# A change to a kernel

A Trainium2 kernel in raw Bass. Each change is traced through the code before it is run; then its result is given, and at the end why.

## The inputs

From the reference program:

~~~python
D_MODEL = 1024
BATCH = 1
SEQ = 1024
DEPTH = 1
N_META = 16
BLOCK = 128
SB_HEADS = 8
SB_HEAD_DIM = 64
SB_WIDTH = SB_HEADS * SB_HEAD_DIM
HG_HEADS = 4
HG_EXPAND = 128
HG_HEAD_DIM = 128
HG_F_WIDTH = HG_HEADS * HG_EXPAND
HG_WIDTH = HG_HEADS * HG_HEAD_DIM
MIX_WIDTH = SB_WIDTH + HG_WIDTH
IN_WIDTH = 3 * SB_WIDTH + 2 * HG_F_WIDTH + 2 * HG_WIDTH
D_FF = -(-8 * D_MODEL // (3 * 256)) * 256
RMS_EPS = 1e-6
kernel_name = "hymba_stickbreak_hgrn2_hybrid"
_drawn_inputs = setup_inputs
def setup_inputs(seed: int = 0) -> dict:
    key = jax.random.key(seed)
    ks = jax.random.split(key, 16)
    f32 = jnp.float32
    nrm = lambda k, shape, s: jax.random.normal(k, shape, f32) * s
    return {
        "x": nrm(ks[0], (BATCH, SEQ, D_MODEL), 1.0),
        "meta_tokens": nrm(ks[1], (N_META, D_MODEL), 1.0),
        "norm1_g": 1.0 + nrm(ks[2], (DEPTH, D_MODEL), 0.02),
        "w_in": nrm(ks[3], (DEPTH, D_MODEL, IN_WIDTH), D_MODEL ** -0.5),
        "sb_norm_g": 1.0 + nrm(ks[4], (DEPTH, SB_WIDTH), 0.02),
        "hg_norm_g": 1.0 + nrm(ks[5], (DEPTH, HG_WIDTH), 0.02),
        "hg_lb_logits": nrm(ks[6], (DEPTH + 1, HG_F_WIDTH), 0.5),
        "w_out": nrm(ks[7], (DEPTH, MIX_WIDTH, D_MODEL), MIX_WIDTH ** -0.5),
        "norm2_g": 1.0 + nrm(ks[8], (DEPTH, D_MODEL), 0.02),
        "w_gate": nrm(ks[9], (DEPTH, D_MODEL, D_FF), D_MODEL ** -0.5),
        "w_up": nrm(ks[10], (DEPTH, D_MODEL, D_FF), D_MODEL ** -0.5),
        "w_down": nrm(ks[11], (DEPTH, D_FF, D_MODEL), D_FF ** -0.5),
        "final_norm_g": 1.0 + nrm(ks[12], (D_MODEL,), 0.02),
    }
def setup_inputs(seed=0):
    import zlib
    import numpy as np
    out = dict(_drawn_inputs(seed))
    spreads = {}
    factors = {'sb_norm_g': 4.888, 'hg_norm_g': 7.726, 'norm2_g': 4.975, 'final_norm_g': 2.889}
    for name, (base, spread) in spreads.items():
        noise = np.random.default_rng([zlib.crc32(name.encode()), seed]).standard_normal(out[name].shape)
        drawn = base * np.exp(spread * noise) if base else spread * noise
        out[name] = __import__('jax').numpy.asarray(drawn.astype(out[name].dtype))
    for name, factor in factors.items():
        out[name] = (out[name] * factor).astype(out[name].dtype)
    return out
~~~

## The kernel

This version passes the check below. Parts that the changes do not touch are left out, as marked.

~~~python
import concourse.bass as bass
from concourse import mybir
from contextlib import ExitStack
F32 = mybir.dt.float32
F32R = mybir.dt.float32r
BF16 = mybir.dt.bfloat16
I32 = mybir.dt.int32
ALU = mybir.AluOpType
ACT = mybir.ActivationFunctionType
P = 128
D = 1024
SEQ = 1024
META = 16
L = SEQ + META
KT = D // P
TT = SEQ // P
SB_HEADS, SB_DIM = 8, 64
HG_HEADS, HG_DIM = 4, 128
SB_WIDTH = SB_HEADS * SB_DIM
HG_WIDTH = HG_HEADS * HG_DIM
SBQ, SBK, SBV, HGQ, HGF, HGI, HGG = (512 * n for n in range(7))
D_FF = -(-8 * D // (3 * 256)) * 256
FG = D_FF // 256
EPS = 1e-6
SB_SCALE = SB_DIM ** -0.5
MASKED = -1e30
CW = 256
CHUNK = KT * CW
HALF = 512
UNIT = 4
LEVELS = [1, 2, 4, 8, 16, 32, 64]
class Signal:
    def __init__(self, sem, credit=0):
        self.sem, self.credit = sem, credit
    def done(self, n):
        return n + self.credit
    def free(self, n):
        return n
CUTS = {0: [0, 144], 1: [0, 272], 2: [0, 400], 3: [0, 272, 528], 4: [0, 272, 656], 5: [0, 400, 784],
        6: [0, 400, 912], 7: [0, 272, 656, 1040]}
PIECES = []
# ... lines 42 to 45 left out
OFFSETS = {1: L - 272, 2: 512}
def place_of(n):
    _, b, lo, hi, _, _ = PIECES[n]
    off = OFFSETS.get(b, 0)
    return slice(off + lo, off + hi)
def last_user(n):
    here = place_of(n)
    users = [m for m in range(n) if PIECES[m][5] == PIECES[n][5] and PIECES[m][:2] != PIECES[n][:2] and
             place_of(m).start <= here.stop and here.start <= place_of(m).stop]
    return users[-1] if users else None
PER_PAIR = len(PIECES) // 4
def key_tiles(lo, hi):
    tiles = [(META + P * j, j) for j in range(TT) if lo <= META + P * j < hi]
    return tiles + ([(0, TT)] if lo == 0 else [])
def last_piece(row):
    return max(n for n, pc in enumerate(PIECES) if pc[0] * TT + pc[1] == row)
HALF_ENDS = [last_piece(TT * (e // 2) + 4 * (e % 2) + 3) for e in range(8)]
HEAD_USES = ["a0", "a1", "a2", "b0", "b1", "b2", "bt0", "bt1", "bm", "q0", "q1", "g0", "g1"]
PAIR_USES = HEAD_USES[:11]
NEXT_USES = ["a0", "a1", "a2", "q0", "b0", "b1", "b2", "bt0", "bt1", "bm", "q1"]
LATE_USES = ["a0", "a1", "a2", "q0", "b0", "b1", "b2", "bt0", "bm", "q1", "bt1"]
THIRDS = [slice(0, 352), slice(352, 704), slice(704, L)]
FIRST_USES = ["a0", "b0", "a1", "b1", "a2", "b2"] + HEAD_USES[6:]
USES = [(j, u) for j in range(8) for u in (FIRST_USES if j == 0 else HEAD_USES if j < 4 else
                                 PAIR_USES if j == 4 else NEXT_USES if j == 5 else LATE_USES)]
USE = {ju: n for n, ju in enumerate(USES)}
CHUNKS = []
# ... lines 73 to 79 left out
CHUNK_NO = {c[0]: n for n, c in enumerate(CHUNKS)}
CHUNK_NO["O", 2], CHUNK_NO["O", 3] = len(CHUNKS), len(CHUNKS) + 1
FIRST_FILL = {2: ["b0.0"], 3: ["b0.1"], 4: ["b1.0"], 6: ["b1.1"], 7: ["b2.0"], 8: ["b2.1"], 9: ["bt0"],
              10: ["bt1", "bm"], 12: ["q1.0"], 13: ["q1.1"]}
LATER_FILL = {2: ["a0.0"], 3: ["a0.1"], 4: ["a1.0"], 5: ["a1.1"], 6: ["a2.0"], 7: ["a2.1"], 8: ["q0.0"], 9: ["q0.1"],
              10: ["b0.0", "b0.1"], 11: ["b1.0", "b1.1"], 12: ["b2.0", "b2.1"], 13: ["bt0", "bm"],
              14: ["q1.0"], 15: ["q1.1"], 16: ["bt1"]}
FILL = {}
# ... lines 88 to 90 left out
SUMS_AT = {n + 4 - e % 2: e for e, n in enumerate(HALF_ENDS[:7])}
SPREAD_AT = {n + 2: e for n, e in SUMS_AT.items()}
def hybrid_layer(nc, x, meta, norm1_g, w_in, sb_g, hg_g, lb_logits, w_out, norm2_g,
# ... lines 94 to 101 left out
    with ctx:
        def sb(name, shape, dt=F32, stack=ctx):
            return stack.enter_context(nc.sbuf_tensor(name, shape, dt))
        def signal(name, credit=0):
            return Signal(ctx.enter_context(nc.semaphore(name)), credit)
        ident = sb("ident", [P, P])
# ... lines 108 to 131 left out
        U = UNIT * P
# ... lines 133 to 161 left out
                probs = sb("probs", [P, 2, 2, L], stack=at)
                probs_t = sb("probs_t", [P, 2, HALF], stack=at)
# ... lines 164 to 175 left out
        ps = ctx.enter_context(nc.psum_tensor("ps", [P, 8 * HALF], F32))
        def bank(n, w=HALF, rows=P):
            return ps[0:rows, n * HALF:n * HALF + w]
        X_PARTS = [slice(0, HALF), slice(HALF, SEQ)]
        TOKEN_TILES = [slice(t * P, (t + 1) * P) for t in range(TT)]
        META_COLS = slice(SEQ, L)
        MIX_HG = SB_WIDTH // P
        KEY_HALVES = [slice(0, P // 2), slice(P // 2, P)]
        QUARTERS = [slice(32 * i, 32 * i + 32) for i in range(4)]
        UNITS = [(h, half) for h in range(HG_HEADS) for half in range(2)]
        slots = [(w_hi[:, 0], w_lo[:, 0]), (w_hi[:, 1], w_lo[:, 1]), (d_hi[:], d_lo[:])]
        def out_bank(c, t):
            return 4 + t % (2 if c == 3 else 4)
        def ffn_tile(n, first=False):
            if first:
                return (n % 2, n // 2) + ((6, 4), (7, 5), (0, 1), (2, 3))[n]
            return n // 2, n % 2, 2 * (n % 2), 2 * (n % 2) + 1
        def ffn_slot(c, first=False):
            return slots[{"g": 2, "u": 0, "d": 1}[c] if not first else {"g": 0, "u": 1}[c]]
        def turned_group(weights, tile, cols, psum, a_hi=act_hi, a_lo=act_lo, steps=range(KT)):
            for k in steps:
                c = slice(k * CW + tile * P, k * CW + tile * P + P)
                wh, wl, ah, al = weights[0][:, c], weights[1][:, c], a_hi[:, k, cols], a_lo[:, k, cols]
                nc.tensor.matmul(psum, wh, ah, start=k == 0, stop=False)
                nc.tensor.matmul(psum, wh, al, start=False, stop=False)
                last = nc.tensor.matmul(psum, wl, ah, start=False, stop=k == KT - 1)
            return last
        def natural_group(slot, cols, psum, order=range(KT), before_last=None):
            for n, k in enumerate(order):
                if n == KT - 1 and before_last:
                    before_last()
                c = slice(k * CW, (k + 1) * CW)
                wh, wl, ah, al = w_hi[:, slot, c], w_lo[:, slot, c], tok_hi[:, k, cols], tok_lo[:, k, cols]
                nc.tensor.matmul(psum, ah, wh, start=n == 0, stop=False)
                nc.tensor.matmul(psum, ah, wl, start=False, stop=False)
                last = nc.tensor.matmul(psum, al, wh, start=False, stop=n == KT - 1)
            return last
# ... lines 213 to 234 left out
        scanned, w_done = signal("scanned"), signal("w_done")
        t_done = signal("t_done")
        pt_first, pt_second = signal("pt_first"), signal("pt_second")
# ... lines 238 to 257 left out
        class Norm:
            def __init__(self, name, src, dst, square, a_hi, a_lo):
                self.a_hi, self.a_lo = a_hi, a_lo
                self.src, self.dst, self.square = src, dst, square
                self.summed, self.rooted = signal(name + "_summed"), signal(name + "_rooted")
                self.inverted, self.normed = signal(name + "_inverted"), signal(name + "_normed", 2)
                self.turned = signal(name + "_turned", 2)
                self.hi, self.lo = signal(name + "_hi"), signal(name + "_lo", 4)
            def cols(self, t, rows):
                return META_COLS if rows == META else bass.ts(t, P)
            def stats(self, act, t, s, rows=P):
                act.wait_ge(self.normed.sem, self.normed.free(t + 1))
                nc.scalar.activation(self.square[0:rows, s], self.src(t, s, rows), ACT.Square,
                                     accum_out=ssq[0:rows, s:s + 1]).then_inc(self.summed.sem, 1)
                act.wait_ge(self.summed.sem, self.summed.done(t + 1))
                nc.scalar.activation(std[0:rows, s:s + 1], ssq[0:rows, s:s + 1], ACT.Sqrt,
                                     scale=1.0 / D, bias=eps[0:rows]).then_inc(self.rooted.sem, 1)
            def high(self, act, t, s, rows=P):
                act.wait_ge(self.turned.sem, self.turned.done(t + 1))
                for b in range(2):
                    src = bank(2 * s + b).rearrange("p (k t) -> p k t", k=4)[:, :, 0:rows]
                    nc.scalar.activation(self.a_hi[:, 4 * b:4 * b + 4, self.cols(t, rows)], src, ACT.Copy)\
                        .then_inc(self.hi.sem, 1)
            def scale(self, dve, t, s, rows=P):
                dve.wait_ge(self.rooted.sem, self.rooted.done(t + 1))
                nc.vector.reciprocal(rstd[0:rows, s:s + 1], std[0:rows, s:s + 1]).then_inc(self.inverted.sem, 1)
                dve.wait_ge(self.inverted.sem, self.inverted.done(t + 1))
                dve.wait_ge(self.turned.sem, self.turned.free(t + 1))
                nc.vector.scalar_tensor_tensor(self.dst[0:rows, s], self.src(t, s, rows), rstd[0:rows, s:s + 1],
                                               gain[0:rows], ALU.mult, ALU.mult).then_inc(self.normed.sem, 1)
            def low(self, dve, t, s, rows=P):
                for b in range(2):
                    dve.wait_ge(self.hi.sem, self.hi.done(2 * t + b + 1))
                    src = bank(2 * s + b).rearrange("p (k t) -> p k t", k=4)[:, :, 0:rows]
                    c = self.cols(t, rows)
                    nc.vector.tensor_tensor(self.a_lo[:, 4 * b:4 * b + 4, c], src,
                                            self.a_hi[:, 4 * b:4 * b + 4, c].bitcast(F32),
                                            ALU.subtract).then_inc(self.lo.sem, 1)
            def transposes(self, pe, t, s, rows=P):
                pe.wait_ge(self.normed.sem, self.normed.done(t + 1))
                pe.wait_ge(self.lo.sem, self.lo.free(2 * t + 2))
                for k in range(KT):
                    last = nc.tensor.transpose(bank(2 * s + k // 4)[:, (k % 4) * P:(k % 4) * P + rows],
                                               self.dst[0:rows, s, k * P:(k + 1) * P], ident[0:rows, 0:rows])
                last.then_inc(self.turned.sem, 1)
        def rows_of(t):
            return P if t < TT else META
        n1 = Norm("n1", lambda t, s, rows: x_in[:, t, :] if t < TT else x_meta[:], x_norm, x_sq, act_hi, act_lo)
        n2 = Norm("n2", lambda t, s, rows: h_res[:, t, :], h_norm, h_sq, tok_hi, tok_lo)
        def load_chunk(sp, name):
# ... lines 308 to 320 left out
            for d, src in parts:
                sp.dma_start(d, src).then_inc(w_came.sem, 16 if len(parts) == 2 else 32)
        CHUNK_HALVES = [slice(0, CHUNK // 2), slice(CHUNK // 2, CHUNK)]
        def copy_part(name, c):
            return nc.scalar.activation(w_hi[:, slot_of(name), c], w_raw[:, c], ACT.Copy)
        def high_chunk(act, name, free=None, part=None):
            n = CHUNK_NO[name]
            act.wait_ge(w_came.sem, w_came.done(32 * (n + 1)))
            if free is None and n < len(CHUNKS) and CHUNKS[n][2] is not None:
                free = (p_done, CHUNKS[n][2] + 1)
            if free:
                act.wait_ge(free[0].sem, free[0].done(free[1]))
            last = copy_part(name, slice(0, CHUNK) if part is None else CHUNK_HALVES[part])
            if part != 0:
                last.then_inc(w_high.sem, 1)
        def low_chunk(dve, name, part=None):
            n, s = CHUNK_NO[name], slot_of(name)
            c = slice(0, CHUNK) if part is None else CHUNK_HALVES[part]
            dve.wait_ge(w_high.sem, w_high.done(n + 1))
            last = nc.vector.tensor_tensor(w_lo[:, s, c], w_raw[:, c], w_hi[:, s, c].bitcast(F32), ALU.subtract)
            if part != 0:
                last.then_inc(w_low.sem, 1)
        def slot_of(name):
            return name[1] % 2 if name[0] == "O" else "AB".index(name[0])
        def bank_of(n):
            return (5, 7)[n % 2] if USES[n][0] < 5 else 7
# ... lines 347 to 411 left out
        def right(ap, h):
            return ap.rearrange("p (b two j) -> p b two j", two=2, j=h)[:, :, 1, :]
# ... lines 414 to 442 left out
        def unit_growth(pe, n):
            head, half = UNITS[n]
            pe.wait_ge(k_nat.sem, k_nat.done(n + 1))
            for c in range(UNIT):
                a = (UNIT * half + c) * P
                last = nc.tensor.matmul(bank(6)[:, c * P:(c + 1) * P], kd_nat[:, c * P:(c + 1) * P],
                                        bv[:, head % 2, a:a + P], start=True, stop=True)
            last.then_inc(grown.sem, 1)
        def unit_outputs(pe, n):
            head, half = UNITS[n]
            pe.wait_ge(placed.sem, placed.done(12 * n + 12))
            pe.wait_ge(advanced.sem, advanced.done(4 * n + 3))
            for c in range(UNIT):
                cc, a = slice(c * P, (c + 1) * P), (UNIT * half + c) * P
                nc.tensor.matmul(bank(0)[:, cc], bv[:, head % 2, a:a + P], scores[:, cc], start=True, stop=False)
                last = nc.tensor.matmul(bank(0)[:, cc], state[:, c], qd[128][:, cc], start=False, stop=True)
            last.then_inc(o_done.sem, 1)
        def unit_sums(pe, n):
            pe.wait_ge(h_square.sem, h_square.done(n + 1))
            for c in range(UNIT):
                for rows in QUARTERS:
                    last = nc.tensor.matmul(bank(4)[rows, 2 * P + c:2 * P + c + 1],
                                            (kd_nat, scores)[n % 2][:, c * P + rows.start:c * P + rows.stop],
                                            ones[:, 0:1], start=True, stop=True)
            last.then_inc(h_sum.sem, 1)
        def unit_spread(pe, n):
            pe.wait_ge(h_wide.sem, h_wide.done(n + 1))
            for c in range(UNIT):
                last = nc.tensor.transpose(bank(1 + n % 2)[:, c * P:(c + 1) * P],
                                           (kd_nat, scores)[n % 2][:, c * P:(c + 1) * P], ident[:])
            last.then_inc(h_spread.sem, 1)
        def meta_transpose(pe, head):
            pe.wait_ge(meta_k.sem, meta_k.done(2 * head + 2))
            if head:
                pe.wait_ge(advanced.sem, advanced.done(8 * head))
            nc.tensor.transpose(bank(6, P, META), meta_decay[:, META:], ident[:]).then_inc(meta_turned.sem, 1)
        def meta_growth(pe, head):
            pe.wait_ge(meta_nat.sem, meta_nat.done(head + 1))
            nc.tensor.matmul(bank(6, P), meta_rows[:], bv_meta[0:META, head % 2],
                             start=True, stop=True).then_inc(meta_grown.sem, 1)
        def recurrence_tensor(pe):
# ... lines 484 to 522 left out
        def recurrence_scalar(act):
            def keys(n):
                act.wait_ge(k_turned.sem, k_turned.done(n + 1))
                if n:
                    act.wait_ge(h_sum.sem, h_sum.done(n))
                    if n % 2 == 0:
                        act.wait_ge(h_spread.sem, h_spread.done(n - 1))
                nc.scalar.activation(kd_nat[:], bank(6), ACT.Copy).then_inc(k_nat.sem, 1)
            def outputs(n):
                head, half = UNITS[n]
                act.wait_ge(o_done.sem, o_done.done(n + 1))
                act.wait_ge(grown.sem, grown.done(n + 1))
                nc.scalar.activation((kd_nat, scores)[n % 2][:], bank(0), ACT.Square).then_inc(h_square.sem, 1)
                nc.scalar.activation(mixed[:, MIX_HG + head, X_PARTS[half]], bank(0), ACT.Copy)\
                    .then_inc(o_evac.sem, 1)
            def roots(n):
                act.wait_ge(h_sum.sem, h_sum.done(n + 1))
                if n >= 2:
                    act.wait_ge(h_inv.sem, h_inv.done(n - 1))
                nc.scalar.activation(root[:, 4 * (n % 2):4 * (n % 2) + 4], bank(4)[:, 2 * P:2 * P + 4], ACT.Sqrt,
                                     scale=1.0 / HG_DIM, bias=eps).then_inc(h_root.sem, 1)
            for h in range(-1, HG_HEADS):
# ... lines 545 to 565 left out
                if j < HG_HEADS:
                    act.wait_ge(meta_turned.sem, meta_turned.done(j + 1))
                    nc.scalar.activation(meta_rows[:], bank(6, P, META), ACT.Copy).then_inc(meta_nat.sem, 1)
                    evacuate(act, j, "g0")
                else:
# ... lines 571 to 578 left out
        def tree_steps(dve, n):
            head, half = UNITS[n]
            cols = X_PARTS[half]
            q, f, k = bq[:, head % 2, cols], bf[:, head % 2, cols], bk[:, head % 2, cols]
            def stage(ins, m):
                ins.then_inc(tree.sem, 1)
                dve.wait_ge(tree.sem, tree.done(8 * n + m))
            def side(ap, h, right_):
                return ap.rearrange("p (b two j) -> p b two j", two=2, j=h)[:, :, right_, :]
            def next_total(h):
                if h == P // 2:
                    return nc.vector.tensor_tensor(total[:], fac[h][:, :, 1], fac[h][:, :, 2], ALU.mult)
                s4 = fac[h][:].rearrange("p (b l) e -> p b l e", l=2)
                return nc.vector.tensor_tensor(fac[2 * h][:, :, 1:3], s4[:, :, :, 1], s4[:, :, :, 2], ALU.mult)
            if n:
                dve.wait_ge(placed.sem, placed.done(12 * n))
# ... lines 595 to 601 left out
            stage(next_total(2), 2)
            for m, h in enumerate(LEVELS[1:]):
                if h == P // 2 and n:
                    dve.wait_ge(o_done.sem, o_done.done(n))
# ... lines 606 to 616 left out
        def recurrence_vector(dve):
            def place(n):
# ... lines 619 to 622 left out
                if half == 0 and n:
                    dve.wait_ge(h_spread.sem, h_spread.done(n))
                nc.vector.tensor_tensor(scores[:].rearrange("p (c t) -> p c t", c=UNIT),
                                        bank(0).rearrange("p (c t) -> p c t", c=UNIT),
                                        ident[:].unsqueeze(1).to_broadcast([P, UNIT, P]), ALU.mult)\
                    .then_inc(placed.sem, 1)
                for b in range(4):
                    levels = min(2, len(LEVELS) - 2 * b)
                    v = "p (l c t) -> p l c t"
                    msk = level_mask[:, 2 * b:2 * b + levels, :].unsqueeze(2)\
                        .to_broadcast([P, levels, UNIT, P // 2])
                    nc.vector.tensor_tensor(
                        masked[:, b * HALF:b * HALF + levels * 2 * P].rearrange(v, l=levels, c=UNIT),
                        bank(1 + b, levels * 2 * P).rearrange(v, l=levels, c=UNIT), msk, ALU.mult)\
                        .then_inc(placed.sem, 1)
                for m, h in enumerate(LEVELS):
                    dst = right(scores[:], h)
                    src = masked[:, m * 2 * P:(m + 1) * 2 * P].rearrange("p (a j) -> p a j", j=h)
                    dve.wait_ge(placed.sem, placed.done(12 * n + 5 + m))
                    nc.vector.tensor_tensor(dst, dst, src, ALU.add).then_inc(placed.sem, 1)
                if half:
                    dve.wait_ge(o_done.sem, o_done.done(n))
                    nc.vector.tensor_copy(state[:, 0], state[:, UNIT]).then_inc(started.sem, 1)
                dve.wait_ge(grown.sem, grown.done(n + 1))
                for c in range(UNIT):
                    if c == 0:
                        dve.wait_ge(started.sem, started.done(n + 1))
# ... lines 650 to 655 left out
            def invert(n):
                dve.wait_ge(h_root.sem, h_root.done(n + 1))
                c = slice(4 * (n % 2), 4 * (n % 2) + 4)
                nc.vector.reciprocal(inv[:, c], root[:, c]).then_inc(h_inv.sem, 1)
            def widen(n):
                dve.wait_ge(h_inv.sem, h_inv.done(n + 1))
                dve.wait_ge(h_sum.sem, h_sum.done(n + 1))
                dve.wait_ge(grown.sem, grown.done(n + 1 + (1 - n % 2)))
                c = slice(4 * (n % 2), 4 * (n % 2) + 4)
                nc.vector.tensor_copy((kd_nat, scores)[n % 2][:].rearrange("p (c t) -> p c t", c=UNIT),
                                      inv[:, c].unsqueeze(2).to_broadcast([P, UNIT, P])).then_inc(h_wide.sem, 1)
            def finish(n):
                head, half = UNITS[n]
                m = mixed[:, MIX_HG + head, X_PARTS[half]]
                dve.wait_ge(h_spread.sem, h_spread.done(n + 1))
                nc.vector.scalar_tensor_tensor(m, m, hgg[:, head:head + 1], bank(1 + n % 2), ALU.mult, ALU.mult)\
                    .then_inc(h_scaled.sem, 1)
                dve.wait_ge(h_scaled.sem, h_scaled.done(n + 1))
                nc.vector.tensor_tensor(m, m, gate_buf[head % 2][:, X_PARTS[half]], ALU.mult)\
                    .then_inc(h_mixed.sem, 1)
# ... lines 676 to 708 left out
                    if j:
                        dve.wait_ge(o_done.sem, o_done.done(2 * j))
                    nc.vector.tensor_copy(state[:, 0], bank(6, P)).then_inc(started.sem, 1)
                if h >= 0:
                    invert(2 * h + 1)
                    widen(2 * h + 1)
                    finish(2 * h)
                for half in range(2):
                    if j < HG_HEADS:
                        n = USE[j, f"g{half}"]
                        g = gate_buf[j % 2][:, X_PARTS[half]]
                        dve.wait_ge(p_evac.sem, p_evac.done(n + 1))
                        nc.vector.tensor_tensor(g, g, bank(bank_of(n)), ALU.mult).then_inc(g_silu.sem, 1)
                if h >= 0:
                    if h == HG_HEADS - 1:
                        dve.wait_ge(g_silu.sem, g_silu.done(2 * HG_HEADS))
                    finish(2 * h + 1)
        NP = len(PIECES)
        SCALAR_COPIES = range(3 * PER_PAIR, NP - 2)
        def filling(n):
            for j, part in FILL.get(n, []):
                u, _, piece = part.partition(".")
                yield j, u, int(piece) if piece else None
        def tiles_of(n):
            return key_tiles(PIECES[n][2], PIECES[n][3])
        FILLED_BY = {n: USE[last[-1][0], last[-1][1].partition(".")[0]]
                     for n in SPREAD_AT for last in [[f for m in range(n) for f in FILL.get(m, [])]] if last}
        def attention_tensor(pe):
            def score(n):
                pair, b, lo, hi, width, buf = PIECES[n]
                kv, w = pair % 2, hi - lo
                if b == 0:
                    pe.wait_ge(p_evac.sem, p_evac.done(USE[4 + pair, "q0" if pair else "q1"] + 1))
                if b == 4 and hi == width and pair:
                    pe.wait_ge(p_evac.sem, p_evac.done(USE[4 + pair, "q1"] + 1))
                if n >= 2:
                    pe.wait_ge(sig_done.sem, 2 * (n - 1))
                if n - 4 in SUMS_AT:
                    pe.wait_ge(s_root.sem, SUMS_AT[n - 4] + 1)
                if n - 2 in SUMS_AT:
                    head_norm_tensor(pe, SUMS_AT[n - 2], "sums", bank(n % 2)[:, HALF - 8:HALF])
                for par in range(2):
                    rows = slice(64 * par, 64 * par + 64)
                    last = nc.tensor.matmul(bank(2 * par + n % 2, w), bq[rows, kv, b * P:(b + 1) * P],
                                            bf[rows, kv, lo:hi], start=True, stop=hi < width)
                if hi == width:
                    for par in range(2):
                        last = nc.tensor.matmul(bank(2 * par + n % 2, w)[:, w - P:w], ident_bf[:], hidden_bf[:],
                                                start=False, stop=True)
                last.then_inc(z_done.sem, 1)
            def turn(n):
                buf = PIECES[n][5]
                for par, copied in ((0, pt_first), (1, pt_second)):
                    pe.wait_ge(w_done.sem, 2 * n + par + 1)
                    if n:
                        pe.wait_ge(copied.sem, n)
                    off = OFFSETS.get(PIECES[n][1], 0)
                    for i, (col, _) in enumerate(tiles_of(n)):
                        last = nc.tensor.transpose(bank(4 + 2 * par)[:, i * P:(i + 1) * P],
                                                   probs[:, par, buf, off + col:off + col + P], ident[:])
                    last.then_inc(t_done.sem, 1)
            def values(n):
                pair, b, lo, hi, width, _ = PIECES[n]
                tiles = tiles_of(n)
                pe.wait_ge(pt_first.sem, n + 1)
                pe.wait_ge(pt_second.sem, n + 1)
                e = 2 * pair + b // 4
                if hi == width and b % 4 == 0 and pair:
                    pe.wait_ge(p_evac.sem, p_evac.done(USE[4 + pair, "bt1" if b else "bm"] + 1))
                if hi == width and b % 4 == 0 and e:
                    pe.wait_ge(av_evac.sem, av_evac.done(e))
                for i, (_, t) in enumerate(tiles):
                    for par in range(2):
                        v = bv_meta[:, pair % 2, par * SB_DIM:(par + 1) * SB_DIM] if t == TT else \
                            bv[:, pair % 2, t * P + par * SB_DIM:t * P + (par + 1) * SB_DIM]
                        dst = ps[64 * par:64 * par + 64, 5 * HALF + (b % 4) * P:5 * HALF + (b % 4 + 1) * P]
                        last = nc.tensor.matmul(dst, v, probs_t[:, par, i * P:(i + 1) * P],
                                                start=hi == width and i == 0, stop=lo == 0 and i == len(tiles) - 1)
                if lo == 0 and b % 4 == 3:
                    last.then_inc(av_done.sem, 1)
            project(pe, HG_HEADS + 1, "q0")
            pe.wait_ge(h_mixed.sem, h_mixed.done(2 * HG_HEADS))
            score(0)
            score(1)
            for n in range(NP):
                if n + 2 < NP:
                    score(n + 2)
                if n in SPREAD_AT:
# ... lines 797 to 807 left out
        def head_norm_tensor(pe, e, step, psum):
            if step == "sums":
                pe.wait_ge(s_square.sem, s_square.done(e + 1))
                for c in range(UNIT):
                    for rows in QUARTERS:
                        last = nc.tensor.matmul(psum[rows, 2 * c:2 * c + 2],
                                                squares[:, c * P + rows.start:c * P + rows.stop],
                                                ones_pair[:], start=True, stop=True)
                last.then_inc(s_sum.sem, 1)
            else:
                pe.wait_ge(s_wide.sem, s_wide.done(e + 1))
                for c in range(UNIT):
                    last = nc.tensor.transpose(psum[:, c * P:(c + 1) * P], spread[:, c * P:(c + 1) * P], ident[:])
                last.then_inc(s_spread.sem, 1)
        def head_norm_scalar(act, e, psum):
            act.wait_ge(s_sum.sem, s_sum.done(e + 1))
            if e:
                act.wait_ge(s_inv.sem, s_inv.done(e))
            nc.scalar.activation(root[:, 8:16], psum, ACT.Sqrt, scale=1.0 / SB_DIM, bias=eps)\
                .then_inc(s_root.sem, 1)
        def head_norm_widen(dve, e):
            dve.wait_ge(s_root.sem, s_root.done(e + 1))
            if e:
                dve.wait_ge(s_spread.sem, s_spread.done(e))
            nc.vector.reciprocal(inv[:, 8:16], root[:, 8:16]).then_inc(s_inv.sem, 1)
            dve.wait_ge(s_inv.sem, s_inv.done(e + 1))
            nc.vector.tensor_copy(spread.rearrange("p (c t) -> p c t", c=2 * UNIT),
                                  inv[:, 8:16].unsqueeze(2).to_broadcast([P, 2 * UNIT, SB_DIM]))\
                .then_inc(s_wide.sem, 1)
        def head_norm_finish(dve, e, psum):
            m = mixed[:, e // 2, X_PARTS[e % 2]]
            dve.wait_ge(s_spread.sem, s_spread.done(e + 1))
            dve.wait_ge(av_evac.sem, av_evac.done(e + 1))
            nc.vector.scalar_tensor_tensor(m, m, sbg[:, e // 2:e // 2 + 1], psum, ALU.mult, ALU.mult)\
                .then_inc(s_mixed.sem, 1)
        SPLITS = [(4 + t, half) for t in range(4) for half in range(2)] + \
            [(t, half) for t in range(4) for half in range(2)]
        SPLIT_AT = {3 * PER_PAIR + 3 + i: SPLITS[2 * i:2 * i + 2] for i in range(7)}
        SPLIT_AT[3 * PER_PAIR + 11] = SPLITS[14:15]
        def split_scalar(act, t, half):
            if t < 4:
                act.wait_ge(s_mixed.sem, s_mixed.done(2 * t + half + 1))
            act.wait_ge(p_done.sem, p_done.done(len(USES)))
            nc.scalar.activation(tok_hi[:, t, X_PARTS[half]], mixed[:, t, X_PARTS[half]], ACT.Copy)\
                .then_inc(m_hi.sem, 1)
        def split_vector(dve, t, half):
            dve.wait_ge(m_hi.sem, m_hi.done(SPLITS.index((t, half)) + 1))
            nc.vector.tensor_tensor(tok_lo[:, t, X_PARTS[half]], mixed[:, t, X_PARTS[half]],
                                    tok_hi[:, t, X_PARTS[half]].bitcast(F32), ALU.subtract).then_inc(m_lo.sem, 1)
        CHUNK_AT = {10: ("A", 6), PER_PAIR: ("B", 6), PER_PAIR + 13: ("A", 7), 2 * PER_PAIR + 13: ("O", 0)}
        def attention_scalar(act):
            def sigmoids(n):
                pair, b, lo, hi, width, buf = PIECES[n]
                w, cols = hi - lo, place_of(n)
                act.wait_ge(z_done.sem, z_done.done(n + 1))
                if last_user(n) is not None:
                    act.wait_ge(t_done.sem, t_done.done(2 * last_user(n) + 2))
                for par in range(2):
                    nc.scalar.activation(beta[:, par, buf, cols], bank(2 * par + n % 2, w), ACT.Sigmoid,
                                         scale=-SB_SCALE).then_inc(beta_done.sem, 1)
                for par in range(2):
                    nc.scalar.activation(probs[:, par, buf, cols], bank(2 * par + n % 2, w), ACT.Sigmoid,
                                         scale=SB_SCALE).then_inc(sig_done.sem, 1)
            def out_evac(e):
                act.wait_ge(av_done.sem, av_done.done(e + 1))
                if e:
                    act.wait_ge(s_sum.sem, s_sum.done(e))
                nc.scalar.activation(squares, bank(5), ACT.Square).then_inc(s_square.sem, 1)
                nc.scalar.activation(mixed[:, e // 2, X_PARTS[e % 2]], bank(5), ACT.Copy).then_inc(av_evac.sem, 1)
            def evacuate_filled(n):
                for j, u, piece in filling(n):
                    if piece != 0:
                        evacuate(act, j, u)
            evacuate(act, HG_HEADS + 1, "q0")
            act.wait_ge(h_mixed.sem, h_mixed.done(2 * HG_HEADS))
            sigmoids(0)
            sigmoids(1)
            for n in range(NP):
                if n + 2 < NP:
                    sigmoids(n + 2)
                w = P * len(tiles_of(n))
                act.wait_ge(t_done.sem, t_done.done(2 * n + 1))
                nc.scalar.activation(probs_t[:, 0, 0:w], bank(4, w), ACT.Copy).then_inc(pt_first.sem, 1)
                if n in SCALAR_COPIES:
                    act.wait_ge(t_done.sem, t_done.done(2 * n + 2))
                    nc.scalar.activation(probs_t[:, 1, 0:w], bank(6, w), ACT.Copy).then_inc(pt_second.sem, 1)
                if n in SUMS_AT:
                    head_norm_scalar(act, SUMS_AT[n], bank(n % 2)[:, HALF - 8:HALF])
                evacuate_filled(n)
                if n - 1 in HALF_ENDS:
                    out_evac(HALF_ENDS.index(n - 1))
                for part in range(2):
                    if n - part in CHUNK_AT:
                        high_chunk(act, CHUNK_AT[n - part], None, part)
                for t, half in SPLIT_AT.get(n, []):
                    split_scalar(act, t, half)
            out_evac(7)
        def attention_vector(dve):
            def weigh(n):
                pair, b, lo, hi, width, buf = PIECES[n]
                a, z = place_of(n).start, place_of(n).stop
                for par in range(2):
                    c = beta[:, par, buf, a:z][:, ::-1]
                    dve.wait_ge(beta_done.sem, beta_done.done(2 * n + par + 1))
                    if hi == width:
                        begin = 1.0
                    else:
                        dve.wait_ge(scanned.sem, scanned.done(2 * (n - 1) + par + 1))
                        begin = beta[:, par, buf, z:z + 1]
                    nc.vector.tensor_tensor_scan(c, c, ones[:, 0:1].to_broadcast([P, hi - lo]),
                                                 begin, ALU.mult, ALU.mult).then_inc(scanned.sem, 1)
                end = z if hi < width else z - 1
                for par in range(2):
                    dve.wait_ge(scanned.sem, scanned.done(2 * n + par + 1))
                    dve.wait_ge(sig_done.sem, sig_done.done(2 * n + par + 1))
                    p_ = probs[:, par, buf, a:end]
                    nc.vector.tensor_tensor(p_, p_, beta[:, par, buf, a + 1:end + 1], ALU.mult)\
                        .then_inc(w_done.sem, 1)
            dve.wait_ge(h_mixed.sem, h_mixed.done(2 * HG_HEADS))
            weigh(0)
            weigh(1)
            for n in range(NP):
                w = P * len(tiles_of(n))
                if n in SPREAD_AT:
                    head_norm_finish(dve, SPREAD_AT[n], bank(7))
                if n not in SCALAR_COPIES:
                    dve.wait_ge(t_done.sem, t_done.done(2 * n + 2))
                    nc.vector.tensor_copy(probs_t[:, 1, 0:w], bank(6, w)).then_inc(pt_second.sem, 1)
                if n - 1 in SUMS_AT:
                    head_norm_widen(dve, SUMS_AT[n - 1])
                if n + 2 < NP:
                    weigh(n + 2)
                for part in range(2):
                    if n - 1 - part in CHUNK_AT:
                        low_chunk(dve, CHUNK_AT[n - 1 - part], part)
                for t, half in SPLIT_AT.get(n, []):
                    split_vector(dve, t, half)
        with nc.Block() as blk:
            @blk.sync
            def _(sp):
                for t in range(TT):
                    sp.dma_start(x_in[:, t], x2[t * P:(t + 1) * P, :]).then_inc(x_came[t].sem, 16)
                    if t == 3:
                        load_chunk(sp, ("A", 0))
                sp.dma_start(x_meta[:], meta).then_inc(x_came[TT].sem, 16)
                for name, _, _ in CHUNKS[1:]:
                    load_chunk(sp, name)
                load_chunk(sp, ("O", 2))
                load_chunk(sp, ("O", 3))
                def load(c, j, before):
                    sp.wait_ge(before[0].sem, before[0].done(before[1]))
                    if c == "d":
                        sp.dma_start(w_raw[:].rearrange("p (f n) -> p f n", f=2),
                                     w_down_v[:, bass.ds(2 * j, 2), :]).then_inc(came[c].sem, 16)
                    else:
                        src = w_gate_v if c == "g" else w_up_v
                        sp.dma_start(w_raw[:].rearrange("p (k n) -> p k n", k=KT),
                                     src[:, :, bass.ts(j, CW)]).then_inc(came[c].sem, 16)
# ... lines 966 to 969 left out
                def segment(j):
                    load("d", j - 1, (low["u"], j + 1))
                    load("g", j + 1, (low["d"], j))
                    load("u", j + 1, (low["g"], j + 2))
# ... lines 974 to 985 left out
            def _(pool):
                pool.dma_start(gain[:], norm1_g[0:1, :].to_broadcast([P, D])).then_inc(gain1.sem, 16)
                nc.gpsimd.memset(ident[:], 0.0).then_inc(filled.sem, 1)
                pool.wait_ge(filled.sem, 1)
                nc.gpsimd.affine_select(out=ident[:], in_=ident[:], compare_op=ALU.not_equal, fill=1.0,
                                        base=0, pattern=[[-1, P]], channel_multiplier=1).then_inc(filled.sem, 1)
                with nc.allow_non_contiguous_dma(reason="a gain for each partition"):
# ... lines 993 to 1003 left out
                nc.gpsimd.affine_select(out=hidden_bf[:], in_=hidden_bf[:], compare_op=ALU.is_gt, fill=MASKED,
                                        base=0, pattern=[[-1, P]], channel_multiplier=1)
                for n, h in enumerate(LEVELS):
                    m = level_mask[:, n, :].rearrange("p (b j) -> p b j", j=h)
                    nc.gpsimd.affine_select(out=m, in_=m, compare_op=ALU.is_ge, fill=0.0, base=0,
# ... lines 1009 to 1014 left out
                pool.wait_ge(n1.normed.sem, n1.normed.done(TT + 1))
                pool.wait_ge(n1.turned.sem, n1.turned.done(TT + 1))
                for h in LEVELS[1:]:
                    last = nc.gpsimd.memset(fac[h][:], 1.0)
# ... lines 1019 to 1028 left out
            def _(act):
                act.wait_ge(eps_set.sem, 2)
                nc.scalar.activation(table_load, eps, ACT.Sqrt)
                def stats(t):
                    act.wait_ge(x_came[t].sem, 16)
                    n1.stats(act, t, t % 2, rows_of(t))
                def high_part(t):
                    n1.high(act, t, t % 2, rows_of(t))
# ... lines 1037 to 1063 left out
                def split(c, j, free=None, slot=None):
                    act.wait_ge(came[c].sem, came[c].done(16 * j + 16))
                    if free:
                        act.wait_ge(free[0].sem, free[0].done(free[1]))
                    nc.scalar.activation((slot or ffn_slot(c))[0], w_raw[:], ACT.Copy)\
                        .then_inc(high[c].sem, 1)
                split("g", 0, (o_proj, 3 * TT), ffn_slot("g", True))
# ... lines 1071 to 1080 left out
                def groups(j, par, first=False):
                    for n in range(4):
                        ft, th, g_bank, _ = ffn_tile(n, first)
                        act.wait_ge(gu_done.sem, gu_done.done(4 * j + (n + 1)))
                        nc.scalar.activation(silu[:, n % 2], bank(g_bank), ACT.Sigmoid).then_inc(gate_sig.sem, 1)
                        act.wait_ge(hidden.sem, hidden.done(4 * j + (n + 1)))
                        nc.scalar.activation(f_hi[:, par, ft, X_PARTS[th]], silu[:, n % 2], ACT.Copy)\
                            .then_inc(f_high.sem, 1)
                def next_chunks(j):
                    split("g", j, (gu_done, 4 * j))
                    split("u", j, (gu_done, 4 * j))
                def segment(j, par):
                    split("d", j - 1, (dn_done, 16 * j - 16))
                    groups(j, par)
                    next_chunks(j + 1)
# ... lines 1096 to 1117 left out
            def _(dve):
# ... lines 1119 to 1125 left out
                def scale(t):
                    n1.scale(dve, t, t % 2, rows_of(t))
                def low_part(t):
                    n1.low(dve, t, t % 2, rows_of(t))
# ... lines 1130 to 1137 left out
                dve.wait_ge(filled.sem, 2)
                nc.vector.tensor_copy(ident_bf[:], ident[:])
                dve.wait_ge(consts.sem, 64)
                nc.vector.tensor_tensor(lower_x, logit0, logit1, ALU.subtract).then_inc(bounds.sem, 1)
# ... lines 1142 to 1151 left out
                def add(c, t):
                    if c == 0:
                        dve.wait_ge(x_back[t].sem, 16)
                    dve.wait_ge(o_proj.sem, o_proj.done(TT * c + t + 1))
                    h = h_res[:, t, c * CW:(c + 1) * CW]
                    nc.vector.tensor_tensor(h, h, bank(out_bank(c, t), CW), ALU.add).then_inc(o_add.sem, 1)
                def split(c, j, slot=None):
                    dve.wait_ge(high[c].sem, high[c].done(j + 1))
                    hi_, lo_ = slot or ffn_slot(c)
                    nc.vector.tensor_tensor(lo_, w_raw[:], hi_.bitcast(F32), ALU.subtract).then_inc(low[c].sem, 1)
# ... lines 1162 to 1182 left out
                def gate(j, par, first=False):
                    for n in range(4):
                        ft, th, g_bank, u_bank = ffn_tile(n, first)
                        s_ = silu[:, n % 2]
                        dve.wait_ge(gate_sig.sem, gate_sig.done(4 * j + (n + 1)))
                        nc.vector.tensor_tensor(s_, s_, bank(g_bank), ALU.mult).then_inc(gated.sem, 1)
                        dve.wait_ge(gated.sem, gated.done(4 * j + (n + 1)))
                        nc.vector.tensor_tensor(s_, s_, bank(u_bank), ALU.mult).then_inc(hidden.sem, 1)
                        dve.wait_ge(f_high.sem, f_high.done(4 * j + (n + 1)))
                        nc.vector.tensor_tensor(f_lo[:, par, ft, X_PARTS[th]], s_,
                                                f_hi[:, par, ft, X_PARTS[th]].bitcast(F32), ALU.subtract)\
                            .then_inc(f_low.sem, 1)
                def down_add(j, g):
                    t, half = g // 2, g % 2
                    dve.wait_ge(dn_done.sem, dn_done.done(16 * j + (g + 1)))
                    h = h_res[:, t, X_PARTS[half]]
                    nc.vector.tensor_tensor(h, h, bank(4 + g % 4), ALU.add).then_inc(dn_add.sem, 1)
                def down(j):
                    for g in range(2 * TT):
                        if g == 2:
                            split("g", j + 2)
                        if g == 10:
                            split("u", j + 2)
                        down_add(j, g)
                def segment(j, par):
                    split("d", j - 1)
                    gate(j, par)
                    down(j - 1)
# ... lines 1211 to 1224 left out
                def final(t):
                    s = t % 2
                    dve.wait_ge(e_root.sem, e_root.done(t + 1))
                    nc.vector.reciprocal(rstd[:, s:s + 1], std[:, s:s + 1]).then_inc(e_inv.sem, 1)
                    dve.wait_ge(e_inv.sem, e_inv.done(t + 1))
                    if t >= 2:
                        dve.wait_ge(stored[s].sem, 16 * (t // 2))
                    nc.vector.scalar_tensor_tensor(h_sq[:, s], h_res[:, t, :], rstd[:, s:s + 1], gain[:],
                                                   ALU.mult, ALU.mult).then_inc(e_norm.sem, 1)
# ... lines 1234 to 1240 left out
            def _(pe):
# ... lines 1242 to 1244 left out
                for step in (0, 1, 2, 3, "a0", 4, 5, "b0", 6, 7, "a1", 8, "b1", "a2", "b2"):
                    if isinstance(step, int):
                        n1.transposes(pe, step, step % 2, rows_of(step))
                    else:
                        tiles = min(TT + 1, -(-THIRDS[int(step[1])].stop // P))
                        pe.wait_ge(n1.lo.sem, n1.lo.done(2 * tiles))
                        project(pe, 0, step)
                recurrence_tensor(pe)
                attention_tensor(pe)
                order = [4, 5, 6, 7, 0, 1, 2, 3]
                def first_tile(n, c):
                    ft, th, g_bank, u_bank = ffn_tile(n, True)
                    last = turned_group(ffn_slot(c, True), ft, X_PARTS[th], bank(g_bank if c == "g" else u_bank),
                                        tok_hi, tok_lo)
                    if c == "u":
                        last.then_inc(gu_done.sem, 1)
                    elif n == 3:
                        last.then_inc(gates_used.sem, 1)
                def out_group(c, t):
                    n = TT * c + t
                    if c == 0 and t == 4:
                        pe.wait_ge(m_lo.sem, 16)
                    if t == 0:
                        pe.wait_ge(w_low.sem, w_low.done(CHUNK_NO["O", c] + 1))
                    if n >= 4:
                        pe.wait_ge(o_add.sem, o_add.done(n - 1 if c == 3 and t >= 2 else n - 3))
                    natural_group(c % 2, TOKEN_TILES[t], bank(out_bank(c, t), CW), order).then_inc(o_proj.sem, 1)
                pe.wait_ge(pt_first.sem, NP)
                pe.wait_ge(pt_second.sem, NP)
                pe.wait_ge(m_lo.sem, 15)
                pe.wait_ge(av_evac.sem, 8)
# ... lines 1276 to 1278 left out
                            head_norm_tensor(pe, 7, "sums", bank(7, 8))
# ... lines 1280 to 1302 left out
                def gate_up(j):
                    for n in range(4):
                        ft, th, g_bank, u_bank = ffn_tile(n)
                        if n == 0:
                            pe.wait_ge(low["g"].sem, low["g"].done(j + 1))
                        pe.wait_ge(hidden.sem, hidden.done(4 * j + (n - 1)))
                        turned_group(ffn_slot("g"), ft, X_PARTS[th], bank(g_bank), tok_hi, tok_lo)
                        if n == 0:
                            pe.wait_ge(low["u"].sem, low["u"].done(j + 1))
                        turned_group(ffn_slot("u"), ft, X_PARTS[th], bank(u_bank), tok_hi, tok_lo)\
                            .then_inc(gu_done.sem, 1)
# ... lines 1314 to 1338 left out
_INS = ["x", "meta_tokens", "norm1_g", "w_in", "sb_norm_g", "hg_norm_g", "hg_lb_logits", "w_out",
        "norm2_g", "w_gate", "w_up", "w_down", "final_norm_g"]
_OUTS = [((1, SEQ, D), "float32")]
def kernel(**inputs):
# ... lines 1343 to 1348 left out
    for name in _INS:
        a = _np.ascontiguousarray(inputs[name])
        arrays[f"in_{name}_dram"] = a
        args.append(nc.dram_tensor(f"in_{name}_dram", a.shape, _mybir.dt.from_np(a.dtype), kind="ExternalInput").ap())
    for i, (shape, dtype) in enumerate(_OUTS):
        dt = _mybir.dt.from_np(_np.dtype(dtype))
        args.append(nc.dram_tensor(f"out_{i}_dram", shape, dt, kind="ExternalOutput").ap())
# ... lines 1356 to 1359 left out
~~~

## The check

Each version is built for the chip and then run in the instruction-level simulator with its race detector on. The run must end, and the outputs must be finite and agree with the reference within bounds. A version can fail by a data race, a semaphore race, a deadlock, NaN or inf, wrong values, a read of memory that it has not written, or a refusal by the build. The simulator fills memory that was never written with NaN and refuses most reads of bytes that still belong to an earlier tile.

## Change 1, to the kernel above

~~~diff
--- before.py
+++ after.py
@@ -764,8 +764,10 @@
                         pe.wait_ge(copied.sem, n)
                     off = OFFSETS.get(PIECES[n][1], 0)
                     for i, (col, _) in enumerate(tiles_of(n)):
-                        last = nc.tensor.transpose(bank(4 + 2 * par)[:, i * P:(i + 1) * P],
-                                                   probs[:, par, buf, off + col:off + col + P], ident[:])
+                        for q in KEY_HALVES:
+                            last = nc.tensor.transpose(
+                                bank(4 + 2 * par)[:, i * P + q.start:i * P + q.stop],
+                                probs[q, par, buf, off + col:off + col + P], ident[q, q])
                     last.then_inc(t_done.sem, 1)
             def values(n):
                 pair, b, lo, hi, width, _ = PIECES[n]
~~~

### Trace

1. The diff has one hunk, in `turn(n)` of `attention_tensor`. Each full transpose of a 128×128 block of `probs` becomes two transposes, for `q` in `KEY_HALVES` = [0:64, 64:128]. The input is now `probs[q, par, buf, off+col:off+col+P]`, the identity is `ident[q, q]`, and the output is columns `i*P+q.start : i*P+q.stop` of `bank(4 + 2*par)`. Semaphores are unchanged: waits on `w_done` and `pt_first`/`pt_second`, and one `t_done` increment on `last`.

2. Values. For q=0:64 the input has 64 query partitions and 128 key columns, so its transpose is [128 keys, 64 queries], written to columns i*128+0..63. For q=64:128 the output is columns i*128+64..127. Together they give the same [128, 128] block as before. `probs_t[:, 0, 0:w]` copied from `bank(4, w)` therefore has the same layout that `values` consumes.

3. Is the second identity right? `ident` is built as the 128×128 identity (`affine_select` with `pattern=[[-1, P]]`, `channel_multiplier=1`). `ident[64:128, 64:128]` has ones on its own diagonal, in partitions 64..127, matching the input's partitions. Contraction is 64 on both operands. The output starts at partition 0 and spans 128 partitions. Both start partitions, 0 and 64, are among the legal 0/32/64/96. Shapes and operand memories (SBUF inputs, PSUM output, fp32) close as legal.

4. Bounds and coverage. `CUTS` pieces after the first begin at 16 mod 128, so with at most 3 key tiles, or 3 plus the meta tile at `lo == 0`, i reaches 3. The last write ends at column 3*128+128 = 512 = `HALF`. Each output is inside one bank. Every column of `bank(4, w)` is written by one of the halves before the copy reads it, so no unwritten read appears.

5. Waits before the writes. For piece 0, par 0, `pe.wait_ge(w_done.sem, 1)` precedes the reads of `probs`; for par 1 it is 2. For n=10, the waits are `w_done` 21 with `pt_first` 10, then `w_done` 22 with `pt_second` 10. For the last piece, n=NP-1, they are 2NP-1 and 2NP with `copied` at NP-1. These cover both halves, since they precede the whole inner loop. Evacuation of the bank by the other engine is ordered as before.

6. Does the single `t_done` cover both halves? `last` is the q=64:128 transpose of the final tile. The Trainium skill's TensorE page states that MATMULs start and complete in program order even when tiles overlap, so the increment on the last one covers all of them. Counts stay at 2n+1 and 2n+2. No semaphore count is altered.

7. Neighbours on the tensor engine. Old transposes used all 128 rows, one row group spanning the array, so consecutive ones could not occupy different row tiles. The new pair uses contraction rows 0..63 and 64..127: different row tiles, both 128 columns wide. Can they run at once? Yes: the same page says tiles in distinct row groups overlap, with starts about 4 ns apart, and no wait stands between them in the inner `for q`. Completion order does not make their accesses disjoint in time.

8. Which bank do they write? For n=0, par=0, i=0: half 0 writes bank 4 columns 0..63 on partitions 0..127; half 1 writes bank 4 columns 64..127 on the same partitions. For i=1, half 0 writes 128..191 of the same bank just after half 1 of i=0, alternating row tiles again. For par=1 it is bank 6. The Trainium skill's PSUM page says different row tiles may not access one bank at the same time, that software must order them, and that two writes from different row tiles of one tiling mode into one bank × quadrant raise `PSUM_COLLISION`. Sixty-four fp32 columns is well above the size at which the error was measured.

9. Is that closed by another pattern in the code? `score` also uses row halves (`rows = slice(64 * par, 64 * par + 64)`), but writes `bank(2 * par + n % 2, w)`, so par 0 and par 1 go to different banks. `values` writes bank 5 from both `par`, but with all 128 contraction rows and output partitions 64*par: column tiles, which may share a bank. `unit_sums` likewise uses column quarters. None of these orders the new pair, and `turn` has no wait inside its tile loop.

10. Weighing. Arithmetic, bounds, written coverage, identity and semaphore counts hold. The fault met first is in the first `turn`: two unordered row-tile writes to bank 4, repeated for every tile of every piece. No deadlock or build rule comes before it. The forecast is a PSUM bank conflict between the two halves; the remaining doubt is whether the check models concurrency of row tiles for transposes.

Verdict before the run: it fails with a data race (chance of passing: 12 in 100).

### Result

The version failed with a data race.

~~~text
PsumBankConflict: PSUM bank conflict (core 0): PE WRITE(ps) and the earlier PE WRITE(ps) both use PSUM bank 4, partitions 0-31, and nothing orders them: the earlier instruction is PE instruction #2186 and engine PE is only synchronized with PE instructions through #2177. PSUM collision: two Tensor Engine matmuls from different row tiles (stationary operands at SBUF partitions 0 and 64, tiling mode 64x128) write the same PSUM bank quadrant (partitions 0-127 and 0-127) without ordering. The PE array runs different row tiles of one tiling mode concurrently; on trn2 this is NRT error 1004 (PSUM_COLLISION) at 4 or more fp32 columns per matmul and silently wrong sums at 1-2 columns.
Prior Instruction I-6201 :  PE Matmult wait:S[w_done]>=1 out=[dt.float32@ps_set+2048:[[4096, 128], [1, 64]]] in=[dt.float32@ident_set:[[128, 64], [1, 64]], dt.float32@probs_set+16:[[4160, 64], [1, 128]]] start_tensor_calc=True stop_tensor_calc=True is_transpose=True tile_size=(64, 128) tile_position=(0, 0) 
Current Instruction I-6202 :  PE Matmult out=[dt.float32@ps_set+2112:[[4096, 128], [1, 64]]] in=[dt.float32@ident_set+8256:[[128, 64], [1, 64]], dt.float32@probs_set+266256:[[4160, 64], [1, 128]]] start_tensor_calc=True stop_tensor_calc=True is_transpose=True tile_size=(64, 128) tile_position=(64, 0) 
~~~

## Trying a fix

Step 8 found this fault: I-6201 and I-6202 write bank 4, columns 0 and 64 onward, from row tiles (0, 0) and (64, 0). A repair needs halves that may share a bank. Splitting keys instead gives disjoint output partitions and needs neither a wait nor another bank.

~~~diff
--- before.py
+++ after.py
@@ -767,6 +767,6 @@
                         for q in KEY_HALVES:
                             last = nc.tensor.transpose(
-                                bank(4 + 2 * par)[:, i * P + q.start:i * P + q.stop],
-                                probs[q, par, buf, off + col:off + col + P], ident[q, q])
+                                bank(4 + 2 * par)[q, i * P:(i + 1) * P],
+                                probs[:, par, buf, off + col + q.start:off + col + q.stop], ident[:])
                     last.then_inc(t_done.sem, 1)
             def values(n):
~~~

Both halves now use all 128 contraction rows, so there is only one row tile, and they write partitions 0-63 and 64-127. Each block receives the same keys by queries, and the copies still find every partition and column written. `t_done` counts and bank use stay unchanged. The remaining risk is a transpose shape rule for an output starting at partition 64; the similar matmuls in `values` make that small. Chance of passing: 92 in 100.

The patched version was refused by the build.

~~~text
DOES NOT COMPILE: (Matmult: I-6202)Source Kernel "kernel:"File "kernel.py",line 768 [INTERNAL_ERROR] [NCC_IBIR151] PSUM partition on transpose matrix multiplication outputs must be 0, got partition 64 instead!
[cut]
~~~

### A second try, on top of the first

The race gave way to a build refusal, so the first patch fell short: the row-tile pair is gone, but its replacement is illegal. The message (cut after its stack lines) says that a transpose's PSUM output must start at partition 0 and got 64. That is I-6202, the second half, because `q` = `KEY_HALVES[1]` puts the output on partitions 64 to 127. The rule is on transposes; `values` already issues ordinary matmuls whose output starts at partition `64 * par`. A repair must keep the key split without transpose mode. A matmul computes lhsT.T @ rhs, so 64 key columns of `probs` as lhsT and `ident` as rhs give the same transposed half. Only the call inside `for q in KEY_HALVES` needs changing; other printed transposes write all partitions from 0.

~~~diff
--- before.py
+++ after.py
@@ -766,7 +766,8 @@
                     for i, (col, _) in enumerate(tiles_of(n)):
                         for q in KEY_HALVES:
-                            last = nc.tensor.transpose(
+                            last = nc.tensor.matmul(
                                 bank(4 + 2 * par)[q, i * P:(i + 1) * P],
-                                probs[:, par, buf, off + col + q.start:off + col + q.stop], ident[:])
+                                probs[:, par, buf, off + col + q.start:off + col + q.stop], ident[:],
+                                start=True, stop=True)
                     last.then_inc(t_done.sem, 1)
             def values(n):
~~~

An ordinary fp32 matmul may write partitions 64-127, as `values` shows, and both halves are column tiles with 128 contraction rows. With `start=True` nothing accumulates: each half overwrites its own partitions, and clearing bits leaves written data alone. The new risk is arithmetic: products with zero must be finite and multiplication by one must keep fp32 accuracy. `probs` holds finite, fully written sigmoid products, so that risk is small. All semaphore counts stay the same. Chance of passing: 90 in 100.

The patched version passed the check.

The run confirms that two 64-key matmuls pass the build, the race detector and the value bounds; the patched version was not run on a chip. It cures the fault without added order, but gives up transpose mode and the 64-row contraction over queries. The first patch never reached the race check. "A repair needs halves that may share a bank" and "A repair must keep the key split" are too strict: a wait between the row tiles, a bank for each, or the full-height transpose would also remove the fault. "other printed transposes write all partitions from 0" is false: `meta_transpose` writes 16. "sigmoid products" is false for each row's last column, a plain sigmoid.

## Why change 1 failed

The Trainium skill's PSUM page gives the deciding rule: different row tiles may not write one bank and quadrant at the same time, even in disjoint columns. The passing kernel was protected because each transpose used all 128 rows, so there was only one row tile.

The first try met a second rule, given by the build: the PSUM output of an fp32 transpose like this one must start at partition 0. An ordinary fp32 matmul, as in `values`, is free of that rule, so it can fill partitions 64 to 127 as a column tile.

A chip would be harmed by the change as first made: the same page measures error 1004 for such writes at 4 or more fp32 columns, and here there are 64.

The trace in hindsight. The forecast was right. One detail of step 4 is false: `CUTS[6]` is [0, 400, 912], so the piece 400..912 holds four key tiles (400, 528, 656, 784) without the meta tile, not at most three. Its i still reaches only 3, so the bound of 512 columns stands. Steps 7 and 8 decided it, and the message names the first pair that they found. Step 9 separates the safe neighbours: `score` gives each row half its own bank, while `values` and `unit_sums` split the output partitions, which is the form that the patched version takes. Step 6 used completion order only for `t_done` and did not mistake it for protection of the bank. The result settles the doubt in step 10, since the checker does treat row-tiled transposes as concurrent. Step 4 takes the piece bounds from `CUTS`, as the lines that build `PIECES` are left out; the finding does not depend on them.

To carry over. When a full-height matmul or transpose is split over contraction partitions, check that two row tiles of one tiling mode which write the same PSUM bank and quadrant are ordered by a wait or an explicit drain, or give each its own bank. Disjoint columns of one bank and completion in program order do not protect them. If the split moves to the output partitions instead, an fp32 transpose, like the ones here, must still start at partition 0; an ordinary fp32 matmul with the identity, like the one in the patched version, need not.
